# A change to a kernel

A Trainium2 kernel in Tile. Each change is traced through the code before it is run; then its result is given, and at the end why.

## The inputs

From the reference program:

~~~python
D_MODEL = 1024
BATCH = 1
SEQ = 1024
DEPTH = 1
CONV_WIDTH = D_MODEL // 2
CONV_KERNEL = 31
N_HEADS = 8
HEAD_DIM = 64
ATT_WIDTH = N_HEADS * HEAD_DIM
N_BRANCH = 2
D_FF = -(-8 * D_MODEL // (3 * 256)) * 256
IN_COLS = 2 * CONV_WIDTH + 3 * ATT_WIDTH + N_BRANCH * D_MODEL
Q_BLOCK = 128
EPS = 1e-6
kernel_name = "hybrid_conformer_stickbreaking_block"
_drawn_inputs = setup_inputs
def setup_inputs(seed: int = 0) -> dict:
    key = jax.random.key(seed)
    ks = jax.random.split(key, 20)
    D = D_MODEL
    return {
        "x": _normal(ks[0], (BATCH, SEQ, D), 1.0),
        "c": _normal(ks[1], (BATCH, D), 1.0),
        "ada_w": _normal(ks[2], (DEPTH, D, 6 * D), D ** -0.5),
        "ada_b": _normal(ks[3], (DEPTH, 6 * D), 0.02),
        "pre_mix_g": 1.0 + _normal(ks[4], (DEPTH, D), 0.02),
        "post_mix_g": 1.0 + _normal(ks[5], (DEPTH, D), 0.02),
        "pre_ffn_g": 1.0 + _normal(ks[6], (DEPTH, D), 0.02),
        "post_ffn_g": 1.0 + _normal(ks[7], (DEPTH, D), 0.02),
        "w_in": _normal(ks[8], (DEPTH, D, IN_COLS), D ** -0.5),
        "conv_w": _normal(ks[9], (DEPTH, CONV_KERNEL, CONV_WIDTH), CONV_KERNEL ** -0.5),
        "conv_b": _normal(ks[10], (DEPTH, CONV_WIDTH), 0.02),
        "conv_ln_g": 1.0 + _normal(ks[11], (DEPTH, CONV_WIDTH), 0.02),
        "conv_ln_b": _normal(ks[12], (DEPTH, CONV_WIDTH), 0.02),
        "w_conv_out": _normal(ks[13], (DEPTH, CONV_WIDTH, D), CONV_WIDTH ** -0.5),
        "w_att_out": _normal(ks[14], (DEPTH, ATT_WIDTH, D), ATT_WIDTH ** -0.5),
        "w_o": _normal(ks[15], (DEPTH, D, D), D ** -0.5),
        "w_ffn_in": _normal(ks[16], (DEPTH, D, 2 * D_FF), D ** -0.5),
        "w_ffn_out": _normal(ks[17], (DEPTH, D_FF, D), D_FF ** -0.5),
    }
def setup_inputs(seed=0):
    import zlib
    import numpy as np
    out = dict(_drawn_inputs(seed))
    spreads = {}
    factors = {'pre_mix_g': 4.644,
     'post_mix_g': 4.761,
     'pre_ffn_g': 4.712,
     'post_ffn_g': 23.298,
     'conv_b': 6.61,
     'conv_ln_g': 25.892,
     'conv_ln_b': 26.178}
    for name, (base, spread) in spreads.items():
        noise = np.random.default_rng([zlib.crc32(name.encode()), seed]).standard_normal(out[name].shape)
        drawn = base * np.exp(spread * noise) if base else spread * noise
        out[name] = __import__('jax').numpy.asarray(drawn.astype(out[name].dtype))
    for name, factor in factors.items():
        out[name] = (out[name] * factor).astype(out[name].dtype)
    return out
~~~

## The kernel

This version passes the check below. Parts that the changes do not touch are left out, as marked.

~~~python
from collections import deque
from contextlib import ExitStack
from itertools import count
import concourse.bass as bass
import concourse.tile as tile
from concourse import mybir
from concourse._compat import with_exitstack
from concourse.masks import make_identity
F32 = mybir.dt.float32
F32R = mybir.dt.float32r
BF16 = mybir.dt.bfloat16
AF = mybir.ActivationFunctionType
# ... lines 13 to 15 left out
P = 128
D = 1024
T = 1024
KT = D // P
CH = 512
NCH = T // CH
HD = 64
# ... lines 23 to 30 left out
FT = 22
# ... lines 32 to 47 left out
EARLY = 9
# ... lines 49 to 51 left out
NH = KT // 2
# ... lines 53 to 68 left out
def tile_block(ctx: ExitStack, tc: tile.TileContext, xT, vecs, crow, ada1, ada2, win, wv, wcv, wat, wo, w1, w2, cvw, out):
    nc = tc.nc
    act, dve, pool, pe = nc.scalar, nc.vector, nc.gpsimd, nc.tensor
    def mkpool(stack, name, bufs=1, **kw):
        return stack.enter_context(tc.tile_pool(name=name, bufs=bufs, reuse_waits="tile", **kw))
    small = mkpool(ctx, "small")
    wp = mkpool(ctx, "wp", 3)
    hp = mkpool(ctx, "hp", 16)
    dp = ctx.enter_context(tc.tile_pool(name="dp", bufs=1, space=DRAM))
# ... lines 78 to 89 left out
    def load(dst, src):
        nc.sync.dma_start(dst, src)
    def store(dst, src):
        nc.gpsimd.dma_start(dst, src)
# ... lines 94 to 100 left out
    ones = small.tile([P, P], F32, name="ones")
# ... lines 102 to 108 left out
    eps = small.tile([P, 1], F32, name="eps")
    pool.memset(eps, EPS)
    mod = small.tile([P, 48], F32, name="mod")
    scale1 = small.tile([P, KT], F32, name="scale1")
    scale2 = small.tile([P, KT], F32, name="scale2")
# ... lines 114 to 129 left out
        act.activation(dst, ps_sum, AF.Abs_reciprocal_sqrt, bias=eps, scale=1.0 / n)
        act.activation(m, ps_sum, AF.Identity, bias=eps, scale=1.0 / n)
# ... lines 132 to 134 left out
    def copy_to(eng, dst, src):
        if eng is act:
            act.activation(dst, src, AF.Copy)
        else:
            eng.tensor_copy(dst, src)
    def load_w(src, name, hi_eng=act, lo_eng=dve):
        raw = wp.tile([P, T], F32, tag="wraw", name=f"{name}_raw")
        load(raw, src)
        hi = wp.tile([P, T], F32R, tag="whi", name=f"{name}_hi")
        lo = wp.tile([P, T], F32R, tag="wlo", name=f"{name}_lo")
        copy_to(hi_eng, hi, raw)
        lo_eng.tensor_tensor(lo, raw, hi, op=ALU.subtract)
        return hi, lo
    def gemm(banks, w, a, kts, woff=0):
        (whi, wlo), (ahi, alo) = w, a
        kl = list(kts)
        n = len(kl)
        for i, k in enumerate(kl):
            cols = slice(woff + i * P, woff + (i + 1) * P)
# ... lines 154 to 169 left out
    with ExitStack() as s0:
# ... lines 171 to 173 left out
            return p0.tile([P, T], F32, tag="sq", name=name, bufs=2)
        cb = sgp.tile([P, D], F32, name="cb", bufs=1)
        aws, xs, w0s = {}, [], []
# ... lines 177 to 187 left out
        rstd = p0.tile([P, T], F32, name="rstd0")
# ... lines 189 to 194 left out
        with tc.high_priority(offset=SOONER):
# ... lines 196 to 200 left out
            for k in range(KT):
                if k == 0:
                    act.activation(rstd, xs[k], AF.Square)
                else:
                    sq = sq_tile0(f"sq{k}")
# ... lines 206 to 221 left out
        def gemm_k(banks, w, k):
            cols = slice(k * P, (k + 1) * P)
# ... lines 224 to 227 left out
        for k in range(KT):
            with tc.high_priority(offset=SOONER):
                shift, scale = mod[:, k:k + 1], scale1[:, k:k + 1]
# ... lines 231 to 233 left out
                else:
# ... lines 235 to 237 left out
                    act.activation(shift, psh[:, k:k + 1], AF.Identity, bias=vec[:, C_ADAB + k:C_ADAB + k + 1],
                                   scale=1.0)
# ... lines 240 to 244 left out
                hi, lo = (hp.tile([P, T], F32R, tag="act", name=f"{nm}{k}") for nm in ("hhi", "hlo"))
# ... lines 246 to 257 left out
    HK = KT // 2
    GP = dve
# ... lines 260 to 262 left out
    def w_op(name, src, hi_eng, lo_eng):
        t = wp.tile([P, 2, CH], F32R, tag=("whi", "wlo")[next(uid) % 2], name=name)
        copy_to(hi_eng, t[:, 0], src)
        lo_eng.tensor_tensor(t[:, 1], src, t[:, 0], op=ALU.subtract)
        return t[:, 0], t[:, 1]
    def prod0(bank_, w, b, first=True):
        for j in range(HK):
            cols = slice(j * P, (j + 1) * P)
# ... lines 271 to 279 left out
    with ExitStack() as sC:
        pc = mkpool(sC, "pc")
        with ExitStack() as sA:
# ... lines 283 to 305 left out
            def conv(ct):
# ... lines 307 to 310 left out
                for hf in range(2):
                    cv = bank(f"pcv{ct}_{hf}")
                    o = sgp.tile([P, NG // 2, TM], F32, tag="sg", name=f"co{ct}_{hf}", bufs=2)
                    for gi in range(NG // 2):
                        g = hf * (NG // 2) + gi
                        for d in range(SH):
                            n, at = divmod((g * SH + d) * P, T)
                            if n == len(wts):
                                wts.append(wp.tile([P, T], F32, tag="wraw", name=f"cvw{ct}_{n}"))
# ... lines 320 to 322 left out
                    for gi in range(NG // 2):
                        b = C_CB + ct * NG + hf * (NG // 2) + gi
                        act.activation(o[:, gi], cv[:, gi * TM:(gi + 1) * TM], AF.Identity, bias=vec[:, b:b + 1],
                                       scale=1.0)
                    load(u_d[ct][hf * (NG // 2):(hf + 1) * (NG // 2)].rearrange("g p m -> p g m"), o)
            def v_half(hf):
                w = [load_w(wv[hf, g], f"wv{hf}_{g}", act, pool if hf else dve) for g in range(2)]
                tiles = []
                for tb in range(KT):
# ... lines 332 to 335 left out
                    for k in range(KT):
                        whi, wlo = w[k // 4]
# ... lines 338 to 347 left out
            def qk_pair(p):
# ... lines 349 to 351 left out
                A, B = slice(0, HD), slice(HD, P)
# ... lines 353 to 378 left out
            def head(p, hh, qst, kst, klo, vts, oT):
# ... lines 380 to 385 left out
                for ci, c in enumerate(order):
# ... lines 387 to 391 left out
                    for sc in range(nsc - 1, -1, -1):
                        probs = []
                        for i in (2 * c, 2 * c + 1):
                            W = P * (i + 1)
# ... lines 396 to 419 left out
                        for jp in range(min(c, 2 * sc + 1), 2 * sc - 1, -1):
# ... lines 421 to 432 left out
                            for jj in range(2):
                                j = 2 * jp + jj
                                lhs = vts[j][:, hidx].rearrange("p a d -> p (a d)")
                                cols = slice(jj * 256, jj * 256 + 256)
# ... lines 437 to 471 left out
            for i in GPAIRS:
                raw = wp.tile([P, T], F32, tag="wraw", name=f"ew{i}")
                load(raw, win[20 + 2 * i])
                e = [sgp.tile([P, CH], F32, tag="sg", name=f"ee{q}_{i}", bufs=2) for q in range(2)]
                k1 = bank(f"k1_{i}")
# ... lines 477 to 485 left out
    with ExitStack() as sG:
# ... lines 487 to 492 left out
        def st(name):
# ... lines 494 to 506 left out
        for j in range(HK):
# ... lines 508 to 510 left out
            b11, b12, b21, b22 = f[0][:, :CH], f[0][:, CH:], f[1][:, :CH], f[1][:, CH:]
# ... lines 512 to 518 left out
        def pair_load(i):
            wg = wp.tile([P, T], F32, tag="wraw", name=f"gw{i}a")
            load(wg, win[20 + 2 * i])
            wu = wp.tile([P, T], F32, tag="wraw", name=f"gw{i}b")
            load(wu, win[21 + 2 * i])
            pairs[i] = wg, wu
            p1s[i] = xt(f"ga{i}")
            load(p1s[i], e_d0[i])
        def sig_out(t, n, c):
            act.activation(t, t, AF.Sigmoid, bias=0.0, scale=1.0)
            store(s_d[n][:, c * CH:(c + 1) * CH], t)
        def other_five(i):
            wg, wu = pairs[i]
            p1 = p1s[i]
            a11, a12, a21, a22 = wg[:, :CH], wg[:, CH:], wu[:, :CH], wu[:, CH:]
            s1, s2, s3 = (st(f"g{nm}_{i}") for nm in ("s1", "s2", "s3"))
            v, w_, c21 = xt(f"gv_{i}"), xt(f"gw_{i}"), xt(f"gc_{i}")
            dve.tensor_tensor(s1, a21, a22, op=ALU.add)
            dve.tensor_tensor(s2, s1, a11, op=ALU.subtract)
            s2o = w_op(f"s2o_{i}", s2, act, GP)
            dve.tensor_tensor(s3, a11, a21, op=ALU.subtract)
            s4 = s2
            dve.tensor_tensor(s4, a12, s2, op=ALU.subtract)
            ka, kc = bkg(f"ka_{i}"), bkg(f"kc_{i}")
            prod0(ka, s2o, "T2")
            dve.tensor_tensor(v, ka, p1, op=ALU.add)
            prod0(kc, w_op(f"s1o_{i}", s1, act, GP), "T1")
            dve.tensor_tensor(w_, kc, p1, op=ALU.add)
            prod0(ka, w_op(f"s3o_{i}", s3, act, GP), "T3", False)
            dve.tensor_tensor(w_, ka, w_, op=ALU.add)
            sig_out(w_, 2 * i + 1, 1)
            prod0(kc, w_op(f"s4o_{i}", s4, act, dve), "B22", False)
            dve.tensor_tensor(v, kc, v, op=ALU.add)
            sig_out(v, 2 * i, 1)
            prod0(ka, w_op(f"a22_{i}", a22, act, dve), "T4", False)
            dve.tensor_tensor(c21, ka, p1, op=ALU.add)
            sig_out(c21, 2 * i + 1, 0)
        cacc, chi, clo, yc, wcs = [], [], [], [], {}
        def split_r(src, names, hi_eng, lo_eng):
            hi, lo = (hp.tile([P, T], F32R, tag="act", name=nm) for nm in names)
            copy_to(hi_eng, hi, src)
            lo_eng.tensor_tensor(lo, src, hi, op=ALU.subtract)
            return hi, lo
        def ln_all():
            for ct in range(CONVT):
                t = hp.tile([P, T], F32, tag="act", name=f"cr{ct}")
                load(t, channels(u_d[ct]))
                cacc.append(t)
            for c in range(NCH):
                cs = slice(c * CH, (c + 1) * CH)
                la, lm, ls = (hp.tile([P, 2, CH], F32, tag="act", name=f"l{nm}{c}") for nm in "ams")
                s0_, s1_, mean = la[:, 0], la[:, 1], lm[:, 0]
# ... lines 571 to 575 left out
                pe.matmul(pm, ones, s0_, start=True, stop=True)
                act.activation(mean, pm, AF.Copy, bias=0.0, scale=1.0 / 512)
                for ct in range(CONVT):
                    dve.tensor_tensor(cacc[ct][:, cs], cacc[ct][:, cs], mean, op=ALU.subtract)
                    if ct == 0:
                        act.activation(s1_, cacc[ct][:, cs], AF.Square)
                    else:
                        act.activation(ls[:, ct % 2], cacc[ct][:, cs], AF.Square)
                        (dve if c in LN_DVE1 else pool).tensor_tensor(s1_, s1_, ls[:, ct % 2], op=ALU.add)
                pvv = psg.tile([P, CH], F32, tag="ln", name=f"lnv{c}", bufs=1)
                pe.matmul(pvv, ones, s1_, start=True, stop=True)
                rstd_from(s0_, lm[:, 1], s1_, pvv, 512)
                for ct in range(CONVT):
                    dve.tensor_tensor(cacc[ct][:, cs], cacc[ct][:, cs], s0_, op=ALU.mult)
            for ct in range(CONVT):
# ... lines 591 to 593 left out
                act.activation(sg, a, AF.Sigmoid, bias=b_, scale=g)
                act.activation(a, a, AF.Identity, bias=b_, scale=g)
                o = hp.tile([P, T], F32, tag="act", name=f"csil{ct}")
                ar, sr = (t.rearrange("p (r m) -> p r m", r=PH) for t in (a, sg))
                (pool if ct in SILU_POOL else dve).tensor_tensor(
                    o.rearrange("p (m r) -> p r m", r=PH), ar, sr, op=ALU.mult)
                cacc[ct] = o
        a2 = deque(range(2 * KT, 4 * KT))
        def ada2_dots(ins, n):
            for _ in range(n):
                col = a2.popleft()
                w = pg.tile([P, D], F32, tag="f", name=f"ada2_{col}", bufs=2)
                load(w, ada2[col - 2 * KT])
                with tc.issue_after(ins.ins):
                    dot_c(w, cb, col)
        def y_conv(n):
            if n % 2 == 0:
                wcs[n // 2] = load_w(wcv[n // 2], f"wc{n}", act, dve)
            y = flat(ot(f"yc{n}"))
            load(y, s_d[n])
            yb = {c: bkg(f"pyc{n}_{c}") for c in range(NCH)}
            gemm(yb, wcs[n // 2], (chi, clo), range(4), woff=(n % 2) * CH)
            for c in range(NCH):
                cs = slice(c * CH, (c + 1) * CH)
                last = dve.tensor_tensor(y[:, cs], yb[c], y[:, cs], op=ALU.mult)
            yc.append(y)
            return last
        pair_load(GPAIRS[0])
        for q, i in enumerate(GPAIRS):
# ... lines 623 to 628 left out
        for ct in range(CONVT):
            hi, lo = split_r(cacc[ct], (f"chi{ct}", f"clo{ct}"), act, dve)
            chi.append(hi)
            clo.append(lo)
# ... lines 633 to 635 left out
        for p in range(4):
            of = wp.tile([P, T], F32, tag="wraw", name=f"of{p}")
            load(of, o_d[p])
            hi, lo = (flat(ot(f"{nm}{p}", F32R)) for nm in ("ohi", "olo"))
            copy_to(act, hi, of)
            dve.tensor_tensor(lo, of, hi, op=ALU.subtract)
            ohi.append(hi)
            olo.append(lo)
        wa = None
        for n in range(KT):
            if n % 2 == 0:
                wa = load_w(wat[n // 2], f"wa{n}", act, dve)
            sg = [xt(f"sga{n}_{c}") for c in range(NCH)]
            yb = {c: bkg(f"pya{n}_{c}") for c in range(NCH)}
            gemm(yb, wa, (ohi, olo), range(4), woff=(n % 2) * CH)
            y = yc[n]
            for c in range(NCH):
                cs = slice(c * CH, (c + 1) * CH)
                load(sg[c], s_d[8 + n][:, cs])
                last = dve.tensor_tensor(sg[c], yb[c], sg[c], op=ALU.mult)
                dve.tensor_tensor(y[:, cs], y[:, cs], sg[c], op=ALU.add)
            hi, lo = split_r(y, (f"mhi{n}", f"mlo{n}"), act, dve)
            mhi.append(hi)
            mlo.append(lo)
        assert not a2
        add_bias(16, 32)
        fold_gate(gpost1, 16, C_POST1)
        load(cb_d, cb)
    sS.close()
    sM.close()
    po_ = mkpool(ctx, "ops")
    nops = [0]
    def op_tile(name):
        nops[0] += 1
        if nops[0] <= 12:
            return po_.tile([P, 2, CH], F32R, tag="op", name=name, bufs=12)
        return hp.tile([P, 2, CH], F32R, tag="act", name=name)
    def make_op(name, src, hi_eng, lo_eng):
        t = op_tile(name)
        copy_to(hi_eng, t[:, 0], src)
        lo_eng.tensor_tensor(t[:, 1], src, t[:, 0], op=ALU.subtract)
        return t
    HK = KT // 2
    B = {}
    e_d = [dp.tile([P, 2, CH], F32, name=f"e_d{f}") for f in range(EARLY)]
    PINNED = tuple(getattr(mybir.EngineType, e) for e in ("PE", "DVE", "Activation"))
    def pin(start):
        last = {}
        for i in nc.cur_bb.bb.instructions[start:]:
            if i.engine not in PINNED:
                continue
            if i.engine in last:
                tc.add_manual_dep(i, last[i.engine].name,
                                  mybir.DependencyInfo(mybir.DependencyClass.NoSync, mybir.DependencyReason.SCHED_ONLY))
            last[i.engine] = i
    with ExitStack() as sF:
        pv = mkpool(sF, "pv")
        psd = mkpool(sF, "psd", 8, space=PSUM)
        def y2(name, dt=F32):
            return pv.tile([P, 2, CH], dt, tag="y2", name=name, bufs=8)
        def flat2(t):
            return t.rearrange("p a b -> p (a b)")
        def wtmp(name):
# ... lines 699 to 705 stand in the diff
            return r
        def wo_part(bank_, w, c, k0, k1):
            cs = slice(c * CH, (c + 1) * CH)
            for k in range(k0, k1):
                cols = slice(k * P, (k + 1) * P)
# ... lines 711 to 717 stand in the diff
            h2[n, c] = y
            act.activation(y, bank_, AF.Identity, bias=0.0, scale=gpost1[:, n:n + 1])
            if c not in ysum:
# ... lines 721 to 729 stand in the diff
            return ps_sum
        xrt = {}
        def xr_load(c):
            for n in range(0, KT, 2):
                xrt[c, n // 2] = t = po_.tile([P, 2, CH], F32, tag="op", name=f"xr{c}_{n}", bufs=12)
                for q in range(2):
                    load(t[:, q], xT[n + q][:, c * CH:(c + 1) * CH])
        def res_mul(c, n, r):
            dve.tensor_tensor(h2[n, c], h2[n, c], r, op=ALU.mult)
        def res_add(c, n):
            y, xr = h2[n, c], xrt[c, n // 2][:, n % 2]
# ... lines 741 to 757 stand in the diff
        for n in range(KT):
            yb = dbank(f"pwo0_{n}")
            w = load_w(wo[n], f"wo0_{n}", act, dve)
            wo_part(yb, w, 0, 0, KT)
            pairs_w[n] = w
            if n == HK:
                xr_load(0)
            if n < KT - 1:
                last = evac(0, n, yb)
                for col in ((), (32, 33), (34, 35), (36, 37), (38,), (39,), ())[n]:
                    w = flat2(y2(f"ada2_{col}"))
                    load(w, ada2[col - 2 * KT])
                    with tc.issue_after(last.ins):
# ... lines 771 to 983 stand in the diff
            lo_eng.tensor_tensor(t[:, 1], src, t[:, 0], op=ALU.subtract)
            return t[:, 0], t[:, 1]
        def prod(bank_, w, b, first=True):
            hi, lo = w
            for j in range(HK):
                cols = slice(j * P, (j + 1) * P)
                t = B[b, j]
                for s, (st, mv) in enumerate(((hi, 0), (hi, 1), (lo, 0))):
                    pe.matmul(bank_, st[:, cols], t[:, mv], start=(first and j == 0 and s == 0),
                              stop=(j == HK - 1 and s == 2), skip_group_check=not first)
        def w2_forms(j):
            a11, a12, a21, a22 = (wtmp(f"w2r{q}_{j}") for q in range(4))
            for q, t in enumerate((a11, a12, a21, a22)):
                load(t, w2[j][:, q])
            def put(i, src):
                t = y2(f"w2o_{j}_{i}", F32R)
                copy_to(act, t[:, 0], src)
                dve.tensor_tensor(t[:, 1], src, t[:, 0], op=ALU.subtract)
                store(w_d[j][:, i], t.bitcast(F32))
            dve.tensor_tensor(a22, a21, a22, op=ALU.add)
            put(W_S1, a22)
            dve.tensor_tensor(a21, a11, a21, op=ALU.subtract)
            put(W_S3, a21)
            dve.tensor_tensor(a11, a22, a11, op=ALU.subtract)
# ... lines 1008 to 1016 stand in the diff
            early = f < EARLY
            ka, kc = bk("ka"), bk("kc")
            p1s = y2(f"p1_{f}")
            p1, sil0 = p1s[:, 0], p1s[:, 1]
            uw = y2(f"uw_{f}")
            u2, w_ = uw[:, 0], uw[:, 1]
            if early:
                load(p1s, e_d[f])
            else:
                prod(ka, w_op(f"a11_{f}", a11, act, dve), "B11")
                act.activation(p1, ka, AF.Copy)
                kb = bk("kb")
                prod(kb, w_op(f"a12_{f}", a12, act, dve), "B21")
                dve.tensor_tensor(sil0, kb, p1, op=ALU.add)
            act.activation(sil0, sil0, AF.Silu, bias=0.0, scale=1.0)
            def take(dst, src):
                if early:
# ... lines 1034 to 1067 stand in the diff
    with ExitStack() as sG:
        pg = mkpool(sG, "pg")
        psg = mkpool(sG, "psg", 4, space=PSUM)
        def g_tile(name):
            return po_.tile([P, 2, CH], F32, tag="op", name=name, bufs=12)
        def h_tile(name, dt=F32):
            return hp.tile([P, 2, CH], dt, tag="act", name=name)
        def x_tile(name):
            return pg.tile([P, 2, CH], F32, tag="xr", name=name, bufs=4)
        def bank(name):
            return psg.tile([P, CH], F32, tag="main", name=name)
        def op2(name, src, hi_eng, lo_eng, t=None):
            if t is None:
                t = pg.tile([P, 2, CH], F32R, tag="gt", name=name, bufs=GT)
            copy_to(hi_eng, t[:, 0], src)
            lo_eng.tensor_tensor(t[:, 1], src, t[:, 0], op=ALU.subtract)
            return t[:, 0], t[:, 1]
        def wop2(name, src, hi_eng, lo_eng):
            t = wp.tile([P, 2, CH], F32R, tag=("whi", "wlo")[next(uid) % 2], name=name)
            copy_to(hi_eng, t[:, 0], src)
            lo_eng.tensor_tensor(t[:, 1], src, t[:, 0], op=ALU.subtract)
            return t[:, 0], t[:, 1]
        ka = [psg.tile([P, CH], F32, tag="ka", name=f"ka_{n}") for n in range(NH)]
        def mm(dst, w, g, n, first, last, more=False):
            cols = slice(n * P, (n + 1) * P)
            for s, (st, mv) in enumerate(((0, 0), (0, 1), (1, 0))):
                pe.matmul(dst, w[st][:, cols], g[mv], start=first and s == 0, stop=last and s == 2,
                          skip_group_check=more)
        ahead = deque()
        def pull(n):
            while todo and len(ahead) < n:
                fn, j = todo.popleft()
                ahead.append(fn(j))
        def gate_dots(n):
            cbt = wp.tile([P, D], F32, tag="wraw", name=f"cb_{n}")
            load(cbt, cb_d)
            for q in range(2):
                w = wp.tile([P, D], F32, tag="wraw", name=f"ada2_{40 + n + q}")
                load(w, ada2[24 + n + q])
                dot_c(w, cbt, 40 + n + q)
        def sweep(name, prep, first, kc=None):
            bks = [ka, kc or [bank(f"{name}_{n}") for n in range(NH)]]
            kept = []
            for j in range(FH):
                pull(1 + AHEAD)
                ops = prep(j, ahead.popleft())
# ... lines 1114 to 1119 left out
                else:
                    kept.append(ops)
            pull(AHEAD)
            for i in range(2):
                for n in range(NH):
                    for jj, ops in enumerate(kept):
                        mm(bks[i][n], *ops[i], n, False, jj == LASTJ - 1, not first[i])
            return bks[1]
        def add(eng, o, a, b):
            eng.tensor_tensor(o, a, b, op=ALU.add)
        def sub(eng, o, a, b):
            eng.tensor_tensor(o, a, b, op=ALU.subtract)
        X = [g_tile(f"X{j}") for j in range(FH)]
        Y = [h_tile(f"Y{j}") for j in range(FH)]
        T4 = []
        def w_ready(j, i):
            t = wp.tile([P, 2, CH], F32R, tag=("whi", "wlo")[next(uid) % 2], name=f"w2f{i}_{j}")
            load(t.bitcast(F32), w_d[j][:, i])
            return t[:, 0], t[:, 1]
        def load1(j):
            x = X[j]
            w = wp.tile([P, 2, CH], F32, tag="wraw", name=f"wa_{j}")
            load(w, w2[j][:, :2])
            load(x, g_d[j][:, :, 0])
# ... lines 1144 to 1148 left out
        def load2(j):
            x, y = X[j], Y[j]
            ws = w_ready(j, W_S2), w_ready(j, W_S1)
            load(y, g_d[j][:, :, 1])
# ... lines 1153 to 1165 left out
        def prep3(j, ws):
            x, y = X[j], Y[j]
            r = [(ws[0], op2(f"gt3_{j}", y[:, 0], act, dve)), (ws[1], op2(f"gb22_{j}", y[:, 1], act, dve))]
            with tc.high_priority(offset=-LATER):
                T4.append(op2(f"gt4_{j}", x[:, 1], act, dve, h_tile(f"gt4_{j}", F32R)))
            return r
        def load4(j):
            w = wp.tile([P, 2, CH], F32, tag="wraw", name=f"wd_{j}")
            load(w[:, 0], w2[j][:, 3])
# ... lines 1175 to 1185 left out
        def sum_sq(name, ys):
            acc = pg.tile([P, CH], F32, tag="acc", name=name, bufs=2)
            for n, y in enumerate(ys):
                if n == 0:
                    act.activation(acc, y, AF.Square)
                else:
                    sq = sq_tile(f"{name}_{n}")
                    act.activation(sq, y, AF.Square)
                    add(dve, acc, acc, sq)
            return acc
        def finish(c, h, ps_sum, yy, last=None):
            n = ps_sum.shape[-1]
            cols = slice(h * n, (h + 1) * n)
            dcols = slice(c * CH + h * n, c * CH + (h + 1) * n)
            rs = pg.tile([P, CH], F32, tag="rs", name=f"frs{c}{h}", bufs=2)[:, :n]
            m, a = (sq_tile(f"frs{c}{h}{i}")[:, :n] for i in "ma")
            rstd_from(rs, m, a, ps_sum, D)
            for m in range(4):
                xr = xrs[c, m]
                y = ytile[yy[m // 2], m % 2]
                for i in range(2):
                    yi = y[:, i, cols]
                    if c == 0 and m < 2:
                        dve.tensor_tensor(yi, yi, rs, op=ALU.mult)
                    else:
                        src = last[2 * (m - 2) + i][:, cols] if last else yi
                        dve.scalar_tensor_tensor(yi, src, gpost2[:, 2 * m + i:2 * m + i + 1], rs, op0=ALU.mult,
                                                 op1=ALU.mult)
                    add(dve, yi, yi, xr[:, i, cols])
                load(out[2 * m:2 * m + 2, :, dcols].rearrange("n p t -> p n t"), y[:, :, cols])
        xrs = {}
        def load_x1(c, alloc):
            for m in range(4):
                t = alloc(f"xr{c}_{m}")
                for i in range(2):
                    load(t[:, i], x1_d[2 * m + i][:, c * CH:(c + 1) * CH])
# ... lines 1222 to 1227 left out
        for n in range(NH):
            act.activation(c11[n], ka[n], AF.Copy)
        for n in range(NH):
            add(dve, c11[n], b2[n], c11[n])
        with tc.high_priority(offset=-LATER):
            acc0 = sum_sq("acc0", c11)
            for m in range(2):
                load(c11_d[:, 2 * m:2 * m + 2], ytile["c11", m])
        kc = sweep("pb", prep2, (False, True))
        for n in range(NH):
            act.activation(c12[n], ka[n], AF.Copy)
        for n in range(NH):
            act.activation(c22[n], kc[n], AF.Copy)
        add_bias(40, 48)
        fold_gate(gpost2, 40, C_POST2)
        sweep("pc", prep3, (False, False), kc)
# ... lines 1244 to 1247 left out
        W = CH // 2
# ... lines 1249 to 1270 left out
        for h in range(2):
            cols = slice(h * W, (h + 1) * W)
# ... lines 1273 to 1278 left out
            for n in range(NH):
                sq = sq_tile(f"fsq{h}_{n}")[:, :W]
# ... lines 1281 to 1295 left out
def kernel(**inputs):
# ... lines 1297 to 1332 left out
        "wo": _tiles(a["w_o"][0]),
        "w1": _tiles(a["w_ffn_in"][0]),
# ... lines 1335 to 1339 left out
    for name, arr in host.items():
        arr = np.ascontiguousarray(arr)
        arrays[f"in_{name}_dram"] = arr
        args.append(nc.dram_tensor(f"in_{name}_dram", arr.shape, mybir.dt.from_np(arr.dtype), kind="ExternalInput").ap())
    args.append(nc.dram_tensor("out_0_dram", (KT, P, T), F32, kind="ExternalOutput").ap())
# ... lines 1345 to 1349 left out
~~~

## The check

Each version is built for the chip and then run in the instruction-level simulator with its race detector on. The run must end, and the outputs must be finite and agree with the reference within bounds. A version can fail by a data race, a semaphore race, a deadlock, NaN or inf, wrong values, a read of memory that it has not written, or a refusal by the build. The simulator fills memory that was never written with NaN and refuses most reads of bytes that still belong to an earlier tile. Tile gives a tile its slot at its first write; tiles of one tag take their slots in the order in which the code first writes them, while other ready work may be reordered; a deadlock over slots is found when the kernel is built.

## Change 1, to the kernel above

~~~diff
--- before.py
+++ after.py
@@ -699,7 +699,7 @@
             return pv.tile([P, CH], F32, tag="wt", name=name, bufs=9)
         def dbank(name):
             return psd.tile([P, CH], F32, tag="main", name=name)
-        h2, ysum, ynext = {}, {}, {}
+        h2, ysum, ysq, ynext = {}, {}, {}, {}
         def rstd(name, ps_sum):
             r, m, a = (wtmp(f"{name}{i}") for i in ("r", "m", "a"))
             rstd_from(r, m, a, ps_sum, D)
@@ -711,7 +711,7 @@
                 for q, (st, mv) in enumerate(((w[0], mhi), (w[0], mlo), (w[1], mhi))):
                     pe.matmul(bank_, st[:, cols], mv[k][:, cs], start=(k == 0 and q == 0),
                               stop=(k == KT - 1 and q == 2))
-        def evac(c, n, bank_):
+        def evac_a(c, n, bank_):
             if (n % HK, c) not in ynext:
                 ynext[n % HK, c] = y2(f"y{c}_{n % HK}")
             y = ynext[n % HK, c][:, n // HK]
@@ -721,9 +721,14 @@
                 ysum[c] = wtmp(f"ysum{c}")
                 act.activation(ysum[c], bank_, AF.Square)
             else:
-                sq = wtmp(f"ysq{c}_{n}")
-                act.activation(sq, bank_, AF.Square)
-                return dve.tensor_tensor(ysum[c], ysum[c], sq, op=ALU.add)
+                ysq[c, n] = wtmp(f"ysq{c}_{n}")
+                act.activation(ysq[c, n], bank_, AF.Square)
+        def evac_d(c, n):
+            if (c, n) in ysq:
+                return dve.tensor_tensor(ysum[c], ysum[c], ysq[c, n], op=ALU.add)
+        def evac(c, n, bank_):
+            evac_a(c, n, bank_)
+            return evac_d(c, n)
         def total(name, src):
             ps_sum = dbank(name)
             pe.matmul(ps_sum, ones, src, start=True, stop=True)
@@ -741,17 +746,6 @@
             dve.tensor_tensor(y, y, xr, op=ALU.add)
             store(x1_d[n][:, c * CH:(c + 1) * CH], y)
             act.activation(xr, y, AF.Square)
-        def res(c, r, ns):
-            ns = list(ns)
-            res_mul(c, ns[0], r)
-            for n, m in zip(ns, ns[1:] + [None]):
-                if m is not None:
-                    res_mul(c, m, r)
-                res_add(c, n)
-        def scaled(c, n, r):
-            y = h2[n, c]
-            dve.tensor_tensor(y, y, r, op=ALU.mult)
-            act.activation(y, y, AF.Identity, bias=mod[:, 24 + n:25 + n], scale=scale2[:, n:n + 1])
         pairs_w = {}
         cb2 = flat2(y2("cb2"))
         load(cb2, cb_d)
@@ -771,213 +765,6 @@
                         dot_c(w, cb2, col)
         add_bias(32, 40)
         fold_scale(scale2, 32, C_PRE2)
-        begin = len(nc.cur_bb.bb.instructions)
-        WORDER = (5, 6, 7, 4, 3, 2, 1, 0)
-        wes = {}
-        def early_w(f):
-            wes[f] = load_w(w1[f], f"we{f}", act, dve)
-        yb1 = {}
-        def step(k, k0=0, k1=KT):
-            n = WORDER[k]
-            if k0 == 0:
-                yb1[k] = dbank(f"pwo1_{n}")
-            wo_part(yb1[k], pairs_w[n], 1, k0, k1)
-        def step_w(k):
-            n = WORDER[k]
-            pairs_w[n] = load_w(wo[n], f"wo1_{n}", act, dve)
-        def step_out(k):
-            evac(1, WORDER[k], yb1[k])
-        evac(0, KT - 1, yb)
-        step(0, 0, 4)
-        psq = total("psq0", ysum[0])
-        step(0, 4)
-        r = rstd("yrs0", psq)
-        res(0, r, (0, 1, 2))
-        step(1)
-        step_out(0)
-        step_w(3)
-        res(0, r, (3, 4, 5))
-        step(2)
-        step_out(1)
-        res(0, r, (6, 7))
-        step_w(4)
-        xsum = wtmp("xsum0")
-        def xs(n):
-            return xrt[0, n // 2][:, n % 2]
-        dve.tensor_tensor(xsum, xs(0), xs(1), op=ALU.add)
-        dve.tensor_tensor(xsum, xsum, xs(2), op=ALU.add)
-        step(3)
-        step_out(2)
-        for n in range(3, KT):
-            dve.tensor_tensor(xsum, xsum, xs(n), op=ALU.add)
-        step_w(5)
-        step(4, 0, 6)
-        psx = total("psx0", xsum)
-        step(4, 6)
-        step_out(3)
-        step_w(6)
-        xr_load(1)
-        r = rstd("xrs0", psx)
-        scaled(0, 0, r)
-        scaled(0, 1, r)
-        scaled(0, 2, r)
-        step(5)
-        step_out(4)
-        step_w(7)
-        for n in range(3, KT):
-            scaled(0, n, r)
-        B_AT = {n: op_tile(f"b{n}_0") for n in range(KT)}
-        def make_b(n, eng):
-            t, y = B_AT[n], h2[n, 0]
-            copy_to(eng, t[:, 0], y)
-            dve.tensor_tensor(t[:, 1], y, t[:, 0], op=ALU.subtract)
-            B[("B11" if n < HK else "B21"), n % HK] = t
-        for n in range(4):
-            make_b(n, dve)
-        step(6)
-        step_out(5)
-        early_w(0)
-        for n in range(4, 6):
-            make_b(n, act)
-        step(7)
-        step_out(6)
-        early_w(1)
-        for n in range(6, KT):
-            make_b(n, act)
-        es, kbs = {}, {}
-        def ke(f, i):
-            bn = ("B11", "B21")[i]
-            kb = kbs[f, i] = dbank(f"ke{f}_{i}")
-            wf = wes[f]
-            for j in range(HK):
-                cols = slice(i * CH + j * P, i * CH + (j + 1) * P)
-                t = B[bn, j]
-                for q, (st, mv) in enumerate(((0, 0), (0, 1), (1, 0))):
-                    pe.matmul(kb, wf[st][:, cols], t[:, mv], start=(j == 0 and q == 0),
-                              stop=(j == HK - 1 and q == 2))
-        def e_first(f):
-            es[f] = wtmp(f"e0_{f}")
-            act.activation(es[f], kbs[f, 0], AF.Copy)
-            store(e_d[f][:, 0], es[f])
-        def e_second(f):
-            e1 = wtmp(f"e1_{f}")
-            dve.tensor_tensor(e1, kbs[f, 1], es[f], op=ALU.add)
-            store(e_d[f][:, 1], e1)
-        def t2_sub(j):
-            b11, b12, b22 = h2[j, 0], h2[j, 1], h2[HK + j, 1]
-            dve.tensor_tensor(b11, b12, b11, op=ALU.subtract)
-            t2 = t2s[j] = wtmp(f"t2_{j}")
-            dve.tensor_tensor(t2, b22, b11, op=ALU.subtract)
-        def operand(b, j, src):
-            t = op_tile(f"{b}_{j}o")
-            act.activation(t[:, 0], src, AF.Copy)
-            B[b, j] = t
-            return lambda: dve.tensor_tensor(t[:, 1], src, t[:, 0], op=ALU.subtract)
-        t2s = {}
-        ke(0, 0)
-        step_out(7)
-        early_w(2)
-        psq = total("psq1", ysum[1])
-        ke(0, 1)
-        e_first(0)
-        r = rstd("yrs1", psq)
-        res(1, r, (0, 1, 2, 3))
-        ke(1, 0)
-        ke(1, 1)
-        e_first(1)
-        res(1, r, (4, 5, 6, 7))
-        ke(2, 0)
-        ke(2, 1)
-        e_first(2)
-        psx = dbank("psx1")
-        def px(n):
-            pe.matmul(psx, ones, xrt[1, n // 2][:, n % 2], start=(n == 0), stop=(n == KT - 1))
-        for n in range(4):
-            px(n)
-        early_w(3)
-        e_second(0)
-        ke(3, 0)
-        for n in range(4, KT):
-            px(n)
-        early_w(4)
-        e_second(1)
-        ke(3, 1)
-        r = rstd("xrs1", psx)
-        scaled(1, 0, r)
-        scaled(1, 4, r)
-        scaled(1, 1, r)
-        scaled(1, 5, r)
-        e_first(3)
-        early_w(5)
-        ke(4, 0)
-        ke(4, 1)
-        e_first(4)
-        scaled(1, 2, r)
-        scaled(1, 6, r)
-        t2_sub(0)
-        scaled(1, 3, r)
-        scaled(1, 7, r)
-        t2_sub(1)
-        los = [operand("T2", 0, t2s[0])]
-        e_second(2)
-        e_second(3)
-        t2_sub(2)
-        los.append(operand("T2", 1, t2s[1]))
-        t2_sub(3)
-        for j in (2, 3):
-            los.append(operand("T2", j, t2s[j]))
-        early_w(6)
-        ke(5, 0)
-        ke(5, 1)
-        e_first(5)
-        for lo in los:
-            lo()
-        e_second(4)
-        los = [operand("T1", j, h2[j, 0]) for j in range(HK)]
-        early_w(7)
-        ke(6, 0)
-        ke(6, 1)
-        e_first(6)
-        for lo in los:
-            lo()
-        for j in range(HK):
-            b21, b12, b22 = h2[HK + j, 0], h2[j, 1], h2[HK + j, 1]
-            dve.tensor_tensor(b12, b22, b12, op=ALU.subtract)
-            dve.tensor_tensor(b21, b21, t2s[j], op=ALU.subtract)
-        e_second(5)
-        early_w(8)
-        los = [operand("T3", j, h2[j, 1]) for j in range(HK)]
-        ke(7, 0)
-        ke(7, 1)
-        e_first(7)
-        raws = {}
-        def raw_w(f):
-            wg = wp.tile([P, T], F32, tag="wraw", name=f"w1g{f}")
-            load(wg, w1[f])
-            wu = wp.tile([P, T], F32, tag="wraw", name=f"w1u{f}")
-            load(wu, w1[FT + f])
-            raws[f] = wg[:, :CH], wg[:, CH:], wu[:, :CH], wu[:, CH:]
-        raw_w(0)
-        a11, a12, a21, a22 = raws[0]
-        s1, s2 = wtmp("s1_0"), wtmp("s2_0")
-        dve.tensor_tensor(s1, a21, a22, op=ALU.add)
-        dve.tensor_tensor(s2, s1, a11, op=ALU.subtract)
-        sums0 = s1, s2
-        for lo in los:
-            lo()
-        e_second(6)
-        los = [operand("T4", j, h2[HK + j, 0]) for j in range(HK)]
-        for lo in los:
-            lo()
-        ke(8, 0)
-        ke(8, 1)
-        e_first(8)
-        los = [operand("B22", j, h2[HK + j, 1]) for j in range(HK)]
-        for lo in los:
-            lo()
-        e_second(7)
-        e_second(8)
-        pin(begin)
         def w_op(name, src, hi_eng, lo_eng):
             t = wp.tile([P, 2, CH], F32R, tag=("whi", "wlo")[next(uid) % 2], name=name)
             copy_to(hi_eng, t[:, 0], src)
@@ -1008,9 +795,301 @@
             put(W_S2, a11)
             dve.tensor_tensor(a12, a12, a11, op=ALU.subtract)
             put(W_S4, a12)
-        for f in range(FT):
-            if f:
-                raw_w(f)
+        dsh = small.tile([P, HK], F32, name="dsh")
+        dve.tensor_tensor(dsh, mod[:, 24 + HK:24 + KT], mod[:, 24:24 + HK], op=ALU.subtract)
+        begin = len(nc.cur_bb.bb.instructions)
+        WORDER = (5, 6, 7, 4, 3, 2, 1, 0)
+        raws, wes, yb1, kbs, es, T2 = {}, {}, {}, {}, {}, {}
+        B_AT = {n: op_tile(f"b{n}_0") for n in range(KT)}
+        def wl(key, src):
+            raws[key] = wp.tile([P, T], F32, tag="wraw", name=f"w_{key}_raw")
+            load(raws[key], src)
+        def wh(key):
+            hi = wp.tile([P, T], F32R, tag="whi", name=f"w_{key}_hi")
+            copy_to(act, hi, raws[key])
+            wes[key] = hi
+        def wlo(key):
+            lo = wp.tile([P, T], F32R, tag="wlo", name=f"w_{key}_lo")
+            dve.tensor_tensor(lo, raws[key], wes[key], op=ALU.subtract)
+            wes[key] = wes[key], lo
+        def W(k):
+            return f"o{k}"
+        def S(k, k0=0, k1=KT):
+            if k0 == 0:
+                yb1[k] = dbank(f"pwo1_{k}")
+            wo_part(yb1[k], pairs_w[WORDER[k]] if k < 3 else wes[W(k)], 1, k0, k1)
+        def ya(k):
+            evac_a(1, WORDER[k], yb1[k])
+        def yd(k):
+            evac_d(1, WORDER[k])
+        def root(name, ps):
+            r, m, a = (wtmp(f"{name}{i}") for i in "rma")
+            act.activation(r, ps, AF.Abs_reciprocal_sqrt, bias=eps, scale=1.0 / D)
+            act.activation(m, ps, AF.Identity, bias=eps, scale=1.0 / D)
+            def rest():
+                dve.tensor_tensor(a, r, r, op=ALU.mult)
+                dve.scalar_tensor_tensor(a, m, -0.5, a, op0=ALU.mult, op1=ALU.mult)
+                dve.scalar_tensor_tensor(r, a, 1.5, r, op0=ALU.add, op1=ALU.mult)
+                return r
+            return rest
+        def xs(c, n):
+            return xrt[c, n // 2][:, n % 2]
+        def xadd(c, acc, *ns):
+            for n in ns:
+                dve.tensor_tensor(acc, acc, xs(c, n), op=ALU.add)
+        def norm(c, n, r):
+            y = h2[n, c]
+            dve.scalar_tensor_tensor(y, y, scale2[:, n:n + 1], r, op0=ALU.mult, op1=ALU.mult)
+        def shift(n):
+            return mod[:, 24 + n:25 + n]
+        def bh(t, n, c):
+            act.activation(t[:, 0], h2[n, c], AF.Identity, bias=shift(n), scale=1.0)
+        def bl(t, n, c):
+            dve.scalar_tensor_tensor(t[:, 1], h2[n, c], shift(n), t[:, 0], op0=ALU.add, op1=ALU.subtract)
+        def b0h(*ns):
+            for n in ns:
+                bh(B_AT[n], n, 0)
+                B[("B11" if n < HK else "B21"), n % HK] = B_AT[n]
+        def b0l(*ns):
+            for n in ns:
+                bl(B_AT[n], n, 0)
+        def ke(f, i):
+            if i == 0:
+                kbs[f] = dbank(f"ke{f}")
+            for j in range(HK):
+                cols = slice(i * CH + j * P, i * CH + (j + 1) * P)
+                t = B[("B11", "B21")[i], j]
+                for q, (st, mv) in enumerate(((0, 0), (0, 1), (1, 0))):
+                    pe.matmul(kbs[f], wes[f][st][:, cols], t[:, mv], start=(i == 0 and j == 0 and q == 0),
+                              stop=(j == HK - 1 and q == 2), skip_group_check=i > 0)
+        def e(f, i):
+            t = wtmp(f"e{i}_{f}")
+            act.activation(t, kbs[f], AF.Copy)
+            store(e_d[f][:, i], t)
+        def hi_of(b, j, src):
+            B[b, j] = t = op_tile(f"{b}_{j}o")
+            act.activation(t[:, 0], src, AF.Copy)
+        def lo_of(b, j, src):
+            t = B[b, j]
+            dve.tensor_tensor(t[:, 1], src, t[:, 0], op=ALU.subtract)
+        def t12(j):
+            b11, b12, b22 = h2[j, 0], h2[j, 1], h2[HK + j, 1]
+            dve.tensor_tensor(b11, b12, b11, op=ALU.subtract)
+            T2[j] = wtmp(f"t2_{j}")
+            dve.scalar_tensor_tensor(T2[j], b22, shift(HK + j), b11, op0=ALU.add, op1=ALU.subtract)
+            hi_of("T2", j, T2[j])
+        def t3(j):
+            b12, b22 = h2[j, 1], h2[HK + j, 1]
+            dve.scalar_tensor_tensor(b12, b22, dsh[:, j:j + 1], b12, op0=ALU.add, op1=ALU.subtract)
+            hi_of("T3", j, b12)
+        def t4(j):
+            b21 = h2[HK + j, 0]
+            dve.scalar_tensor_tensor(b21, b21, shift(HK + j), T2[j], op0=ALU.add, op1=ALU.subtract)
+            hi_of("T4", j, b21)
+        def b22h(j):
+            B["B22", j] = t = op_tile(f"B22_{j}o")
+            bh(t, HK + j, 1)
+        def b22l(j):
+            bl(B["B22", j], HK + j, 1)
+        for k in (3, 4, 5):
+            wl(W(k), wo[WORDER[k]])
+        evac_a(0, KT - 1, yb)
+        evac_d(0, KT - 1)
+        S(0, 0, 4)
+        psq = total("psq0", ysum[0])
+        S(0, 4)
+        fin = root("yrs0", psq)
+        ya(0)
+        wh(W(3))
+        r = fin()
+        def m(n):
+            dve.tensor_tensor(h2[n, 0], h2[n, 0], r, op=ALU.mult)
+        def a(n):
+            res_add(0, n)
+        m(0)
+        m(1)
+        a(0)
+        m(2)
+        a(1)
+        wlo(W(3))
+        wl(W(6), wo[WORDER[6]])
+        m(3)
+        a(2)
+        S(1)
+        ya(1)
+        wh(W(4))
+        m(4)
+        a(3)
+        wlo(W(4))
+        wl(W(7), wo[WORDER[7]])
+        xsum = wtmp("xsum0")
+        dve.tensor_tensor(xsum, xs(0, 0), xs(0, 1), op=ALU.add)
+        m(5)
+        a(4)
+        m(6)
+        xadd(0, xsum, 2)
+        a(5)
+        yd(1)
+        S(2)
+        ya(2)
+        wh(W(5))
+        xadd(0, xsum, 3, 4)
+        m(7)
+        a(6)
+        a(7)
+        wlo(W(5))
+        wl(0, w1[0])
+        xadd(0, xsum, 5, 6, 7)
+        S(3)
+        ya(3)
+        wh(W(6))
+        S(4, 0, 6)
+        psx = total("psx0", xsum)
+        S(4, 6)
+        fin = root("xrs0", psx)
+        xr_load(1)
+        wlo(W(6))
+        wl(1, w1[1])
+        yd(2)
+        yd(3)
+        r = fin()
+        wh(W(7))
+        for n in range(4):
+            norm(0, n, r)
+            b0h(n)
+        wlo(W(7))
+        wl(2, w1[2])
+        S(5)
+        ya(4)
+        wh(0)
+        norm(0, 4, r)
+        norm(0, 5, r)
+        b0l(0, 1)
+        norm(0, 6, r)
+        norm(0, 7, r)
+        b0h(4, 5, 6, 7)
+        b0l(2, 3)
+        wlo(0)
+        wl(3, w1[3])
+        S(6)
+        ya(5)
+        yd(4)
+        yd(5)
+        b0l(4, 5, 6, 7)
+        ya(6)
+        wh(1)
+        yd(6)
+        S(7)
+        ke(0, 0)
+        ya(7)
+        wlo(1)
+        wl(4, w1[4])
+        yd(7)
+        e(0, 0)
+        psq = total("psq1", ysum[1])
+        ke(1, 0)
+        fin = root("yrs1", psq)
+        wh(2)
+        wlo(2)
+        wl(5, w1[5])
+        ke(0, 1)
+        e(1, 0)
+        e(0, 1)
+        r = fin()
+        def m(n):
+            dve.tensor_tensor(h2[n, 1], h2[n, 1], r, op=ALU.mult)
+        def a(n):
+            res_add(1, n)
+        ke(1, 1)
+        m(0)
+        m(4)
+        a(0)
+        m(1)
+        a(4)
+        m(5)
+        a(1)
+        wh(3)
+        e(1, 1)
+        wlo(3)
+        wl(6, w1[6])
+        ke(2, 0)
+        m(2)
+        a(5)
+        m(6)
+        a(2)
+        e(2, 0)
+        m(3)
+        a(6)
+        m(7)
+        a(3)
+        a(7)
+        xsum = wtmp("xsum1")
+        dve.tensor_tensor(xsum, xs(1, 0), xs(1, 4), op=ALU.add)
+        xadd(1, xsum, 1, 5, 2, 6)
+        ke(3, 0)
+        e(3, 0)
+        psx = dbank("psx1")
+        for i, t in enumerate((xsum, xs(1, 3), xs(1, 7))):
+            pe.matmul(psx, ones, t, start=i == 0, stop=i == 2)
+        wh(4)
+        wlo(4)
+        wl(7, w1[7])
+        ke(2, 1)
+        fin = root("xrs1", psx)
+        e(2, 1)
+        ke(3, 1)
+        wh(5)
+        e(3, 1)
+        ke(4, 0)
+        e(4, 0)
+        r = fin()
+        norm(1, 0, r)
+        norm(1, 4, r)
+        t12(0)
+        norm(1, 1, r)
+        norm(1, 5, r)
+        wlo(5)
+        wl(8, w1[8])
+        t12(1)
+        ke(5, 0)
+        ke(4, 1)
+        e(5, 0)
+        e(4, 1)
+        norm(1, 2, r)
+        norm(1, 6, r)
+        t12(2)
+        wh(6)
+        wlo(6)
+        norm(1, 3, r)
+        norm(1, 7, r)
+        t12(3)
+        ke(5, 1)
+        e(5, 1)
+        wh(7)
+        for j in range(HK):
+            lo_of("T2", j, T2[j])
+        wlo(7)
+        ke(6, 0)
+        e(6, 0)
+        ke(7, 0)
+        e(7, 0)
+        for j in range(HK):
+            hi_of("T1", j, h2[j, 0])
+        ke(6, 1)
+        e(6, 1)
+        ke(7, 1)
+        e(7, 1)
+        for j in range(HK):
+            lo_of("T1", j, h2[j, 0])
+        wh(8)
+        wlo(8)
+        def raw_w(f):
+            wg = wp.tile([P, T], F32, tag="wraw", name=f"w1g{f}")
+            load(wg, w1[f])
+            wu = wp.tile([P, T], F32, tag="wraw", name=f"w1u{f}")
+            load(wu, w1[FT + f])
+            raws[f] = wg[:, :CH], wg[:, CH:], wu[:, :CH], wu[:, CH:]
+        def ffn(f):
             a11, a12, a21, a22 = raws.pop(f)
             def bk(nm):
                 return dbank(f"{nm}_{f}")
@@ -1034,34 +1113,71 @@
                     dve.tensor_tensor(dst, src, p1, op=ALU.add)
                 else:
                     act.activation(dst, src, AF.Copy)
-            if f:
-                s1, s2 = wtmp(f"s1_{f}"), wtmp(f"s2_{f}")
-                dve.tensor_tensor(s1, a21, a22, op=ALU.add)
-                dve.tensor_tensor(s2, s1, a11, op=ALU.subtract)
-            else:
-                s1, s2 = sums0
-            prod(ka, w_op(f"s2o_{f}", s2, act, dve), "T2", early)
+            s1, s2 = wtmp(f"s1_{f}"), wtmp(f"s2_{f}")
+            dve.tensor_tensor(s1, a21, a22, op=ALU.add)
+            dve.tensor_tensor(s2, s1, a11, op=ALU.subtract)
+            s2o = w_op(f"s2o_{f}", s2, act, dve)
+            yield
+            prod(ka, s2o, "T2", early)
+            s1o = w_op(f"s1o_{f}", s1, act, dve)
             take(u2, ka)
-            prod(kc, w_op(f"s1o_{f}", s1, act, dve), "T1")
-            take(w_, kc)
+            yield
+            prod(kc, s1o, "T1")
             s3 = wtmp(f"s3_{f}")
             dve.tensor_tensor(s3, a11, a21, op=ALU.subtract)
-            prod(ka, w_op(f"s3o_{f}", s3, act, dve), "T3", False)
-            dve.tensor_tensor(w_, ka, w_, op=ALU.add)
+            s3o = w_op(f"s3o_{f}", s3, act, dve)
+            take(w_, kc)
+            yield
+            prod(ka, s3o, "T3", False)
             s4 = s2
             dve.tensor_tensor(s4, a12, s2, op=ALU.subtract)
-            prod(kc, w_op(f"s4o_{f}", s4, act, dve), "B22", False)
+            s4o = w_op(f"s4o_{f}", s4, act, dve)
+            dve.tensor_tensor(w_, ka, w_, op=ALU.add)
+            yield
+            prod(kc, s4o, "B22", False)
+            a22o = w_op(f"a22_{f}", a22, act, dve)
             dve.tensor_tensor(u2, kc, u2, op=ALU.add)
             act.activation(u2, u2, AF.Silu, bias=0.0, scale=1.0)
             dve.tensor_tensor(w_, w_, u2, op=ALU.mult)
             store(g_d[f % FH][:, f // FH, 1], w_)
-            prod(ka, w_op(f"a22_{f}", a22, act, dve), "T4", False)
+            yield
+            prod(ka, a22o, "T4", False)
             if early:
                 dve.tensor_tensor(p1, ka, p1, op=ALU.add)
                 dve.tensor_tensor(sil0, p1, sil0, op=ALU.mult)
             else:
                 dve.tensor_tensor(sil0, ka, sil0, op=ALU.mult)
             store(g_d[f % FH][:, f // FH, 0], sil0)
+            yield
+        raw_w(0)
+        r0 = ffn(0)
+        ke(8, 0)
+        e(8, 0)
+        next(r0)
+        for j in range(HK):
+            t3(j)
+        ke(8, 1)
+        e(8, 1)
+        next(r0)
+        for j in range(HK):
+            lo_of("T3", j, h2[j, 1])
+        for j in range(HK):
+            b22h(j)
+        next(r0)
+        for j in range(HK):
+            b22l(j)
+        next(r0)
+        for j in range(HK):
+            t4(j)
+        for j in range(HK):
+            lo_of("T4", j, h2[HK + j, 0])
+        next(r0)
+        next(r0)
+        pin(begin)
+        for f in range(1, FT):
+            raw_w(f)
+            for _ in ffn(f):
+                pass
             if f in W2_AT:
                 with tc.high_priority(offset=-W2_LATER):
                     w2_forms(W2_AT.index(f))
~~~

### Trace

1. The diff, hunk by hunk:
   - `ysq` is added to the dictionaries.
   - `evac` is split into `evac_a` (ACT, tags `y2` and `wt`) and `evac_d` (DVE).
   - `res` and `scaled` are removed.
   - The old pinned schedule is removed.
   - A new one follows, starting at `begin`. It has `dsh`, separate `wl`/`wh`/`wlo` for the tags `wraw`/`whi`/`wlo`, `ke` summing two products in one bank, shifts folded into DVE operations, `T2`/`T3`/`T4` operands, and the tags `op` and `act`.
   - The ffn body becomes a generator `ffn(f)` with yields. For `f = 0` its steps are interleaved inside the pinned region, and `pin(begin)` comes after the last `next(r0)`.
   - `ffn(1..21)` run after the pin.

2. Tag `wraw`, 3 slots. W3, W4 and W5 fill them. Each later `wl` follows the `wlo` that last reads the tile it replaces: W6 after `wlo(W(3))`, W7 after `wlo(W(4))`, key 0 after `wlo(W(5))`, and so on to key 8 after `wlo(5)`. `raw_w(0)` then takes the slots of keys 6 and 7, whose `wlo(6)` and `wlo(7)` are already traced. This chain is acyclic.

3. Tags `whi`/`wlo`, 3 slots each. At the start `wo0_5`, `wo0_6` and `wo0_7` hold them. `wh(W(3))` follows `S(0, 4)`, `wh(W(4))` follows `S(1)`, `wh(W(5))` follows `S(2)`, and `wh(W(6))` follows `S(3)`. In the middle, `wh(3)` needs key 0, whose last read `ke(0, 1)` is earlier. `wh(5)` comes after `ke(2, 1)`, and `wh(8)` after `ke(5, 1)`. Then `s2o_0` and `s1o_0` replace key 6, `s3o_0` and `s4o_0` key 7, and `a22_0` one half of key 8, with `ke(8, 1)` traced before. These close.

4. Does `ke` with `start` only at `i == 0` break accumulation? The Trainium skill's PSUM page states that a matmul without the first flag adds where the bit is set and that a first-flag matmul clears bits, over its own bank. `dbank(f"ke{f}")` is a bank of its own, so `ke(f, 1)` adds B21's product to B11's. `e(f, 0)` copies in between and `e(f, 1)` copies the sum. Old `e1 = kbs[f, 1] + es[f]` is the same value.

5. Is the shift algebra kept? With `h2` unshifted, b12 − b11 in rows j carries the same `shift(j)` on both sides, which cancels. `T2 = b22 + shift(HK+j) − b11` is then b22 − (b12 − b11). `t3` adds `dsh` = shift(HK+j) − shift(j), giving b22 − b12. `t4` adds the shift to b21 and subtracts T2. `bl` forms (y + shift) − hi. All agree. These operands lie in SBUF and DVE takes them.

6. Tag `op`, 12 slots: `xr0` takes 4, `xr1` takes 4, and the 8 `B_AT` tiles take the last 4 free slots and the 4 that `xr0` frees after `xsum`. The four T2 tiles take the slots `xr1` frees after the `psx` matmuls, which precede `t12(0)`. The remaining 16 operand tiles use `hp`, freed of `mhi`/`mlo` after `S(7)`. No cycle appears here.

7. Tag `y2`, `bufs=8`. `evac_a` creates `y0_0`..`y0_3` and `y1_0`..`y1_3`, each holding two halves, n and n + HK. These eight are written after `cb2`, so once it and the `ada2_*` tiles are released the eight `y` tiles occupy all eight slots. The next `y2` first write is in `ffn(0)`: `p1s = y2(f"p1_{f}")`, written by `load(p1s, e_d[f])`, since `early` is true for 0 < 9.

8. Which `y2` tiles are still live at the first `next(r0)`? `h2[HK + j, 0]` is read and written by `t4(j)` and read by `lo_of("T4", ...)`, both after the fourth `next(r0)`. So all `y0_j` are live. `h2[j, 1]` and `h2[HK + j, 1]` are read by `t3(j)`, and `h2[HK + j, 1]` again by `b22h(j)` and `b22l(j)`, after the third `next(r0)`. So all `y1_j` are live. All eight slots are held; the earliest to free is `y1_0`, after `b22l(0)`.

9. Does anything before `b22l(0)` depend on `p1_0` having a slot? Inside the generator, before its first `yield`, stands `act.activation(sil0, sil0, AF.Silu, bias=0.0, scale=1.0)`, with `sil0 = p1s[:, 1]`. It is traced in the first `next(r0)` and reads what `load(p1s, e_d[0])` writes. It belongs to the ACT engine, which is in `PINNED`, and lies between `begin` and `pin(begin)`.

10. What does the pin do to it? `pin` adds, for each PE, DVE and ACT instruction, a dependency on the preceding one of that engine. So ACT's chain reads: Silu of `sil0`, then the copies of `s2o_0`, `e(8, 0)`, `t3`'s `hi_of`, and later `bh` for `b22h(0)`. `bl` for `b22l(0)` reads `t[:, 0]`, which that `bh` writes. The releases of `y0_j` are later still.

11. Closing the loop: load of `p1_0` waits for a `y2` slot; the slot waits for `b22l(0)`; `b22l(0)` waits for `b22h(0)`; `b22h(0)` is ordered after Silu; Silu waits for the load. Can another schedule escape? The load itself on the sync queue is not pinned, but it cannot obtain a slot. Reordering of ready work does not pass the pinned ACT edges. Is there a free ninth slot? No: `bufs=8`, and eight tiles were first written earlier in code order. The former version traced `p1_0` after `pin(begin)`, when all B22 and T4 operands were already made, so its release came from finished work; that separation is gone.

12. Remaining places, briefly. In `wt`, 9 slots, at the first `next(r0)` the four `T2` tiles plus `s1_0` and `s2_0` make 6, leaving 3 for `e` temporaries and `s3_0`. `uw_0` would need a second `y2` slot, compounding the same shortage: `take(u2, ka)` in the second step precedes `b22l` on its engine as well.

13. Weighing: the numeric and weight-slot checks close. The cycle of steps 8 to 11 holds on every schedule, as it rests on eight live tiles in eight slots and on pinned ACT order. The forecast is that the scheduler finds no slot for `p1_0` and the build reports a deadlock over slots, before any value is computed.

Verdict before the run: it deadlocks (chance of passing: 4 in 100).

### Result

The version deadlocked.

~~~text
DeadlockException: Deadlock detected!
Tile p1_0_7288 (needed by I-7290, InstDMACopy from kernel.py::91) is waiting for a slot of tag 'y2' of pool 'pv' (bufs=8); all of that tag's slots are held by y0_0_6199, y0_1_6234, y0_2_6276, y0_3_6318, y1_0_6686, y1_1_6537, y1_2_6588, y1_3_6639.
Tile w1u1_7445 (needed by I-7446, InstDMACopy from kernel.py::91) is waiting for a slot of tag 'wraw' of pool 'wp' (bufs=3); all of that tag's slots are held by w1g0_7266, w1g1_7443, w1u0_7268.
If the tiles on a line above must be live at the same time, raise bufs= for their tag or give some of them another tag.
  line 1461, in kernel: with tile.TileContext(nc, schedule_with_timeline_sim=True) as tc:
~~~

## Trying a fix

Steps 8 to 11 found it: `p1_0_7288` is the refused tile, and the eight holders are `y0_0` to `y1_3`. Step 12's `uw_0` needs a second slot, so two `y1` tiles must be finished before the first `next(r0)`. The `w1u1_7445` line only follows.

~~~diff
--- before.py
+++ after.py
@@ -1154,16 +1154,21 @@
         ke(8, 0)
         e(8, 0)
+        for j in range(2):
+            t3(j)
+            lo_of("T3", j, h2[j, 1])
+            b22h(j)
+            b22l(j)
         next(r0)
-        for j in range(HK):
+        for j in range(2, HK):
             t3(j)
         ke(8, 1)
         e(8, 1)
         next(r0)
-        for j in range(HK):
+        for j in range(2, HK):
             lo_of("T3", j, h2[j, 1])
-        for j in range(HK):
+        for j in range(2, HK):
             b22h(j)
         next(r0)
-        for j in range(HK):
+        for j in range(2, HK):
             b22l(j)
         next(r0)
~~~

The last uses of `y1_0` and `y1_1` now precede the Silu in the pinned order, so `p1_0` and `uw_0` each get a slot without a cycle. Space is unchanged: the same 16 operands still share the 16 `act` slots, and `wt` peaks near 8 of 9. `t3` still follows every `t12`, so the values hold. What remains is a fault in the new schedule that the deadlock hid, such as a race or a value beyond its bounds. Chance of passing: 82 in 100.

The patched version passed the check.

The check confirms the cycle's cure, when the kernel is built; nothing was run on a chip. No tag grew, and `ffn(0)` still starts inside the pinned region. In exchange, the `T3` and `B22` work for `j` 0 and 1 now comes before its first step in the DVE and Activation orders. "must be finished before the first `next(r0)`" is false: `uw_0` is first written in the second step, and by the code `y0` tiles would serve too. "precede the Silu in the pinned order" is not exact either: `pin` orders each engine by itself, and `b22l` on DVE has no pinned edge to the Silu on Activation. What counts is that these uses wait for nothing that needs `p1_0`.

## Why change 1 failed

A tile of a full tag can be first written only after some holder's last use, so that use must not wait for the write. `pin(begin)` supplies the fixed order: it gives each PE, DVE and Activation instruction an edge from the previous one on its engine. Before the change `pin(begin)` was called ahead of the lines that trace `p1_0`, when every operand had been built, so no pinned edge led from its readers to a release.

On a chip. The build stops while the instructions are being ordered, so no program exists and nothing reaches a chip.

The trace in hindsight. Steps 8 to 11 decided it.

Step 1 is false on `dsh`, which it counts in the schedule that starts at `begin`: both of its lines stand before `begin`. The cycle does not involve it.

Step 8 is false on `b22h(j)`: "after the third `next(r0)`". It is traced after the second; only `b22l(j)` follows the third. `y1_0` still frees first.

Step 10 is false on the chain "Silu of `sil0`, then the copies of `s2o_0`, `e(8, 0)`". `e(8, 0)` is traced before the first `next(r0)`, so it precedes the Silu. The cycle does not depend on it.

Step 12's second need, `uw_0`, is real by the code, and the patched version frees two tiles; no run tried one alone. The patched version leaves the tag `op` alone and passes, which supports step 6. It also keeps the four `T2` tiles live until `t4`, after the fourth `next(r0)`, so its pass supports step 12's view that `wt` suffices.

To carry over. When a pinned region takes in a stage that first-writes tiles of a full tag, list the tag's live holders at that point and check that the last uses of enough of them wait, through pinned edges, data or slots, for no instruction that needs the new tile. Tracing them before the first such instruction, as the patch does, is one way.
